# A change to a kernel

A Trainium2 kernel in raw Bass. Each change is traced through the code before it is run; then its result is given, and at the end why.

## The inputs

From the reference program:

~~~python
D_MODEL = 4096
BATCH = 1
SEQ = 256
DEPTH = 1
HGRN_HEADS = 16
HGRN_KEY_DIM = 128
HGRN_VAL_DIM = 128
HGRN_KEY_WIDTH = HGRN_HEADS * HGRN_KEY_DIM
HGRN_VAL_WIDTH = HGRN_HEADS * HGRN_VAL_DIM
CHUNK = 64
CONV_WIDTH = 2048
CONV_GROUPS = 16
CONV_K = 3
SPLIT_SIZES = (
    HGRN_KEY_WIDTH,
    HGRN_KEY_WIDTH,
    HGRN_VAL_WIDTH,
    HGRN_VAL_WIDTH,
    CONV_WIDTH,
    CONV_WIDTH,
    CONV_WIDTH,
    CONV_WIDTH,
    D_MODEL,
    D_MODEL,
)
IN_COLS = sum(SPLIT_SIZES)
EPS = 1e-6
kernel_name = "hgrn2_shortconv_gated_hybrid"
_drawn_inputs = setup_inputs
def setup_inputs(seed: int = 0) -> dict:
    key = jax.random.key(seed)
    ks = jax.random.split(key, 12)
    f32 = jnp.float32
    x = jax.random.normal(ks[0], (BATCH, SEQ, D_MODEL), f32)
    norm_w = 1.0 + 0.02 * jax.random.normal(ks[1], (DEPTH, D_MODEL), f32)
    w_in = jax.random.normal(ks[2], (DEPTH, D_MODEL, IN_COLS), f32) * D_MODEL ** -0.5
    lb_logits = 0.5 * jax.random.normal(ks[3], (DEPTH + 1, HGRN_KEY_WIDTH), f32)
    hgrn_norm_w = 1.0 + 0.02 * jax.random.normal(ks[4], (DEPTH, HGRN_VAL_DIM), f32)
    conv_w = jax.random.normal(ks[5], (DEPTH, CONV_K, CONV_WIDTH), f32) * CONV_K ** -0.5
    w_branch_a = jax.random.normal(ks[6], (DEPTH, HGRN_VAL_WIDTH, D_MODEL), f32) * HGRN_VAL_WIDTH ** -0.5
    w_branch_b = jax.random.normal(ks[7], (DEPTH, CONV_WIDTH, D_MODEL), f32) * CONV_WIDTH ** -0.5
    gate_bias = 0.01 * jax.random.normal(ks[8], (DEPTH, 2, D_MODEL), f32)
    w_out = jax.random.normal(ks[9], (DEPTH, D_MODEL, D_MODEL), f32) * D_MODEL ** -0.5
    final_norm_w = 1.0 + 0.02 * jax.random.normal(ks[10], (D_MODEL,), f32)
    return {"x": x, "norm_w": norm_w, "w_in": w_in, "lb_logits": lb_logits,
            "hgrn_norm_w": hgrn_norm_w, "conv_w": conv_w, "w_branch_a": w_branch_a,
            "w_branch_b": w_branch_b, "gate_bias": gate_bias, "w_out": w_out,
            "final_norm_w": final_norm_w}
def setup_inputs(seed=0):
    import zlib
    import numpy as np
    out = dict(_drawn_inputs(seed))
    spreads = {}
    factors = {'norm_w': 3.142, 'hgrn_norm_w': 64.0, 'gate_bias': 25.331, 'final_norm_w': 8.137}
    for name, (base, spread) in spreads.items():
        noise = np.random.default_rng([zlib.crc32(name.encode()), seed]).standard_normal(out[name].shape)
        drawn = base * np.exp(spread * noise) if base else spread * noise
        out[name] = __import__('jax').numpy.asarray(drawn.astype(out[name].dtype))
    for name, factor in factors.items():
        out[name] = (out[name] * factor).astype(out[name].dtype)
    return out
~~~

## The kernel

This version passes the check below. Parts that the changes do not touch are left out, as marked.

~~~python
import concourse.bass as bass
from concourse import mybir
from contextlib import ExitStack
F32 = mybir.dt.float32
F32R = mybir.dt.float32r
U32 = mybir.dt.uint32
ALU = mybir.AluOpType
ACT = mybir.ActivationFunctionType
AX = mybir.AxisListType
P = 128
T = 256
D = 4096
KT = D // P
BW = 2048
KB = BW // P
GW = 256
OW = 512
KC = 2
RING = 4
CD, CB = KT // KC, KB // KC
NP = BW // GW
NM = D // OW
XW = 512
XP = D // XW
XC = 1024
# ... lines 26 to 33 left out
FQ_AT, CONV_AT, MERGED_AT = 24, 2, 3
BRANCH = 2 * CD
MERGE = 2 * CD + 2 * CB
CONV_CHUNK = NP * BRANCH
MERGE_CHUNK = 2 * CONV_CHUNK
OUT_CHUNK = MERGE_CHUNK + NM * MERGE
# ... lines 40 to 42 left out
KH = KT // 2
N_SEVEN = 7
O_SEVEN = 6
M_BYTES = 33 * 1024
QRING = 11
class Plan:
    def __init__(self, kinds):
# ... lines 50 to 52 left out
        for kind in kinds:
            self.units.append((kind, seen[kind]))
            seen[kind] += 1
        sizes = [7 if kind == "S" else 4 for kind in kinds]
        self.first = [sum(sizes[:u]) for u in range(len(sizes))]
        self.blocks = sum(sizes)
        self.sevens = sevens
        self.last_seven = kinds.rindex("S")
    def last_block(self, slots):
# ... lines 62 to 73 stand in the diff
    with ctx:
        def sb(name, shape, dt=F32):
            return ctx.enter_context(nc.sbuf_tensor(name, shape, dt))
        def at(name, shape, offset, dt=F32):
            return nc.alloc_sbuf_tensor_at(name, shape, dt, offset=offset)
        def sem(name):
            return ctx.enter_context(nc.semaphore(name))
        base = (nc.sbuf_base + PERIOD - 1) // PERIOD * PERIOD
        region_u = base
        region_y = region_u + KT * 2 * T * 4
        region_r = region_y + 2 * KB * 2 * T * 4
        region_w = region_r + RING * KC * OW * 4
        region_m = region_w + RING * KC * 2 * OW * 4
        region_g = region_m + M_BYTES
        region_t = region_g + 2 * 2 * OW * 4
        region_end = region_t + 2 * (T + 2) * 4
        ctx.enter_context(nc.sbuf_tensor("arena", [P, (region_end - nc.sbuf_base + 3) // 4], F32))
# ... lines 91 to 101 stand in the diff
        WS = [QS[:, KC * i:KC * i + KC, :] for i in range(RING)]
        RAW = [RP[i // 2][:, i % 2 * KC:(i % 2 + 1) * KC, :] for i in range(RING)]
        region_v = region_m + (QRING - 2 * RING) * 2 * OW * 4
        XT = at("XT", [P, 3, N_SEVEN, P], region_m)
        SV = at("SV", [P, 3, N_SEVEN, 2 * P], region_v, F32R)
        SF32 = at("SF32", [P, 3, N_SEVEN, 2 * P], region_v)
        MB = [at(f"MB{i}", [P, 2, OW], region_m + i * 2 * OW * 4) for i in range(3)]
# ... lines 109 to 111 left out
        RB = at("RB", [P, T], region_m + 2 * NORM_TILES * T * 4 + 4 * P + 4 * T)
# ... lines 113 to 129 left out
        GA, GB = [at(n, [P, 2, OW], region_g + i * 2 * OW * 4) for i, n in enumerate(("GA", "GB"))]
# ... lines 131 to 142 left out
        ST = sb("ST", [P, 20])
        RS = sb("RS", [P, 5, 4])
        EPT = sb("EPT", [P, 1])
        HW0 = VT2[:, 48:49]
        PS = [ctx.enter_context(nc.psum_tensor(f"PS{i}", [P, 2, OW], F32)) for i in range(2)]
        QL = ctx.enter_context(nc.psum_tensor("QL", [P, 4, 512], F32))
        SC = [QL[:, 0, :], QL[:, 1, :]]
        OB, SS = QL[:, 2, :], QL[:, 3, :]
        M_DRAM = nc.dram_tensor("merged_rows", (NM, P, 2, OW), F32, kind="Internal").ap()
# ... lines 152 to 156 left out
        w_used = sem("w_used")
# ... lines 158 to 175 left out
        rms_spread = sem("rms_spread")
# ... lines 177 to 179 left out
        v_sums = sem("v_sums")
        v_hi = sem("v_hi")
        v_ready = sem("v_ready")
# ... lines 183 to 188 left out
        m_back = [sem(f"m_back{i}") for i in range(3)]
        a_out = sem("a_out")
        h_ready = sem("h_ready")
        h_done = sem("h_done")
# ... lines 193 to 208 left out
        m_turned = sem("m_turned")
        m_hi = sem("m_hi")
        m_ready = sem("m_ready")
        xr_loaded = [sem(f"xr_loaded{i}") for i in range(2)]
        h_sq = sem("h_sq")
# ... lines 214 to 219 left out
        stored = sem("stored")
        OUT_PIECES = [(0, 0, out_dve, 1), (0, 1, out_act, 1), (0, 2, out_dve, 2), (0, 3, out_act, 2),
                      (1, 0, out_dve, 3), (1, 1, out_act, 3), (1, 2, out_dve, 4), (1, 3, out_act, 4)]
        def inv_rms(b):
# ... lines 224 to 229 stand in the diff
            return [(first, head, 0)] + ([(0, count - head, head)] if count > head else [])
        block = ctx.enter_context(nc.Block())
        @block.sync
        def _(sp):
            sp.dma_start(VEC0[:, :], norm_w.rearrange("a (k p) -> (a k) p", p=P)).then_inc(gain_loaded, 16)
            def load_x(j):
                cols = slice(j * XW, (j + 1) * XW)
                sp.dma_start(XS[:, :, cols], x[0, :, cols].rearrange("(b p) c -> p b c", p=P)).then_inc(x_loaded[j], 16)
            def rows(c):
                return slice(c * KC * P, (c + 1) * KC * P)
            def load_pair(blocks, i, c, chunk, free=True):
# ... lines 241 to 243 left out
                if free:
                    sp.wait_ge(lo_ready, chunk - (RING - 1))
                dst = RAW[s][:, :, :].rearrange("p k (g c) -> p k g c", g=2)
                for k in range(KC):
                    sp.dma_start(dst[:, k, :, :], src[:, k, :, :]).then_inc(raw_loaded[s], 16)
            def load_wide(w, col, c, chunk):
                s = c % RING
                sp.wait_ge(lo_ready, chunk - (RING - 1))
                src = w[rows(c), bass.ds(col, OW)]
                sp.dma_start(RAW[s][:, :, :], src.rearrange("(k p) c -> p k c", p=P)).then_inc(raw_loaded[s], 16 * KC)
            def load_vectors():
                sp.dma_start(VEC1[0:32, :], lb_logits.rearrange("a (k p) -> (a k) p", p=P)).then_inc(vec_loaded, 16)
                sp.dma_start(VEC2[0:48, :], conv_w.rearrange("a b (k p) -> (a b k) p", p=P)).then_inc(vec_loaded, 16)
                sp.dma_start(VEC2[48:49, :], hgrn_norm_w).then_inc(vec_loaded, 16)
# ... lines 258 to 272 left out
            def load_gates(i, k, c, chunk):
                s = c % RING
                src = w_in[0][k * P:(k + 1) * P, G_A:G_A + 2 * D].rearrange("p (g c) -> p g c", c=D)
                sp.wait_ge(lo_ready, chunk - (RING - 1))
                sp.dma_start(RAW[s][:, :, :], src[:, :, bass.ds((i + 1) * OW - OW, OW)]).then_inc(raw_loaded[s], 16 * KC)
            def merge(i, first=False, last=False):
                chunk = MERGE_CHUNK + MERGE * i
                for u, (_, j) in enumerate(GATES.units):
                    for h in range(2):
                        load_gates(i, j + KH * h, 2 * u + h, chunk + 2 * u + h)
                    if u == 5 and not first:
                        sp.wait_ge(merged, i)
                        sp.dma_start(M_DRAM[bass.ds(i + 1 - 2, 1)].rearrange("o p b c -> p (o b) c"), GA[:, :, :]).then_inc(spilled, 16)
                    if u == 9:
                        if first:
                            sp.wait_ge(y_ready, 2 * NP)
                        else:
                            sp.wait_ge(spilled, 16 * i)
                        cols = bass.ds((i + 1) * OW - OW, OW)
                        sp.dma_start(GA[:, 0, :], gate_bias[0, 0, cols].partition_broadcast(P)).then_inc(bias_loaded, 16)
                        sp.dma_start(GB[:, 0, :], gate_bias[0, 1, cols].partition_broadcast(P)).then_inc(bias_loaded, 16)
                for n, w in enumerate((w_branch_a, w_branch_b)):
                    for c in range(CB):
                        load_wide(w[0], (i + 1) * OW - OW, c, chunk + 2 * CD + n * CB + c)
                        at_c = n * CB + c
                        if last:
                            for m in {3: (0, 1, 2), 9: (3,), 11: (4,), 13: (5,), 15: (6,)}.get(at_c, ()):
                                if m == 0:
# ... lines 301 to 307 stand in the diff
            merge(NM - 1, last=True)
            def load_output(k, col, c, chunk):
                s = c % RING
                sp.wait_ge(lo_ready, chunk - (RING - 1))
                src = w_out[0][k * P:(k + 1) * P, col:col + 2 * OW].rearrange("p (g c) -> p g c", c=OW)
                sp.dma_start(RAW[s][:, :, :], src).then_inc(raw_loaded[s], 16 * KC)
            squared = [4, 6, 10, 14]
            for p, (kind, n, at_chunk, _) in enumerate(OUT_PARTS):
                chunk, col = OUT_CHUNK + at_chunk, n * OW
                width = 2 * OW if kind == "S" else OW
                for c in range(2 * CD if kind == "S" else CD):
                    if kind == "S":
# ... lines 320 to 336 stand in the diff
                sp.dma_start(out[0, half * P:(half + 1) * P, cols], H[:, half, cols]).then_inc(stored, 16)
            sp.wait_ge(stored, 16 * len(OUT_PIECES))
        @block.gpsimd
        def _(pool):
            pool.memset(EPT[:, :], EPS).then_inc(consts, 1)
# ... lines 342 to 357 left out
        def _(act):
            act.wait_ge(consts, EPS_WRITTEN)
            act.activation(ST[:, 19:20], EPT[:, :], ACT.Sqrt)
            def hi(chunk, s, free=True):
                act.wait_ge(raw_loaded[s], (chunk - s) * (16 * KC // RING) + 16 * KC)
                if free:
                    act.wait_ge(w_used, chunk - (RING - 1))
# ... lines 365 to 377 left out
            def attention(a, slot):
                if slot == 1:
                    act.wait_ge(drained, 2 * a + 2)
                    act.activation(pair(SG), VG[:, :, T:2 * T], ACT.Sigmoid).then_inc(gate_g, 1)
# ... lines 382 to 389 left out
            def gates(i):
# ... lines 391 to 395 left out
                act.activation(K[:, :], PRE[:, :], ACT.Copy, scale=-1.0, bias=1.0).then_inc(gate_f, 1)
            def norm_hi(n):
                act.wait_ge(u_scaled, n + 1)
                a = NORM_TILES * n
                act.activation(U[:, a:a + NORM_TILES, 0:T], NT[n % 2][:, :, :], ACT.Copy).then_inc(u_norm_hi, 1)
            def seven_hi(n_th, count, tmp, s1):
                act.wait_ge(v_sums, n_th + 1)
                act.activation(SV[:, :, 0:count, 0:P], SF32[:, :, 0:count, P:2 * P], ACT.Copy)
                act.activation(s1, tmp[:, 2, :, :], ACT.Copy).then_inc(v_hi, 1)
            def branch(i, chunk0, a=None, first=False, is_conv=False, norm=False, scaled=False, last=False):
                for slot in range(SLOTS):
# ... lines 407 to 414 stand in the diff
                        attention(a, slot)
                    if first and slot == 3:
                        act.wait_ge(x_var, 1)
                        act.activation(ST[:, 10:12], ST[:, 8:10], ACT.Sqrt, bias=EPT[:, :], scale=1.0 / D).then_inc(x_std, 1)
# ... lines 419 to 431 left out
                    if is_conv and slot == 7:
                        act.wait_ge(w_used, chunk0 + BRANCH * i + CD)
# ... lines 434 to 438 left out
                    if is_conv and slot == 15:
                        act.wait_ge(w_used, chunk0 + BRANCH * i + 2 * CD)
# ... lines 441 to 495 left out
            def merge(i, first=False, last=False):
                chunk = MERGE_CHUNK + MERGE * i
                group = MERGE_GROUP + 4 * i
                act.wait_ge(v_ready, 1)
                product_hi(GATES, chunk, GATE_BLOCKS * i, 2 * N_SEVEN * i)
                for c in range(2 * CB + RING):
# ... lines 502 to 504 left out
                        hi(chunk + 2 * CD + c, c % RING)
                    if c == RING:
                        act.wait_ge(drained, group + 2)
# ... lines 508 to 521 stand in the diff
            merge(NM - 1, last=True)
            def squares(p, n, tiles):
                act.wait_ge(h_ready, p + 1)
                for g, tile in enumerate(tiles):
                    for b in range(2):
                        act.activation(XR[p % 2][:, b, g * OW:(g + 1) * OW], tile[:, b, :], ACT.Square,
                                       accum_out=SSQ[:, b, n + g:n + g + 1]).then_inc(h_sq, 1)
            n_s = 0
            for p, (kind, n, at_chunk, _) in enumerate(OUT_PARTS):
                chunk = OUT_CHUNK + at_chunk
                if kind == "S":
                    used = GATE_BLOCKS * NM + OUT_BLOCKS * n_s
                    sums = 2 * N_SEVEN * NM + 2 * O_SEVEN * n_s
# ... lines 535 to 541 stand in the diff
                            continue
                        if unit == "S":
                            seven(OUTPUT, chunk, used, sums, u, n_th)
                            n_th += 1
# ... lines 546 to 566 stand in the diff
                               scale=1.0 / D).then_inc(tail_std, 1)
                act.wait_ge(tail_rstd, b + 1)
                for half, c, done, _ in OUT_PIECES:
                    if half == b and done is out_act:
                        piece = H[:, b, c * XC:(c + 1) * XC]
                        act.activation(piece, piece, ACT.Copy, scale=inv_rms(b)).then_inc(out_act, 1)
        @block.vector
        def _(dve):
            def after():
                dve.drain()
# ... lines 577 to 587 left out
            dve.tensor_copy(NW[:, :], PS[0][:, 0, 0:KT]).then_inc(gain_out, 1)
            after()
            def lo(chunk, s):
                dve.wait_ge(hi_ready, chunk + 1)
                dve.tensor_tensor(WS[s][:, :, OW:2 * OW], RAW[s][:, :, :], WS[s][:, :, 0:OW],
                                  ALU.subtract).then_inc(lo_ready, 1)
            for c in range(CD):
# ... lines 595 to 599 left out
                if c % 2 == 1:
                    j = c // 2
                    piece = XS[:, 1, j * XW:(j + 1) * XW]
# ... lines 603 to 615 left out
            def rms_diagonal():
                dve.memset(ONES[:, :], 1.0)
                for b in range(2):
                    op = dve.tensor_scalar(DG[:, b * P:(b + 1) * P], IDN[:, :], inv_rms(b), None, ALU.mult)
                op.then_inc(rms_ready, 1)
            def norm_scale(n):
                k = slice(NORM_TILES * n, NORM_TILES * (n + 1))
                t = NT[n % 2][:, :, :]
                dve.wait_ge(w_used, CONV_CHUNK + BRANCH + NORM_TILES * (n + 1) // KC)
                after()
                dve.tensor_tensor(t, U[:, k, 0:T], U[:, k, T:2 * T], ALU.add)
                after()
                dve.tensor_tensor(t, t, RB[:, :].unsqueeze(1).broadcast_to([P, NORM_TILES, T]), ALU.mult).then_inc(u_scaled, 1)
            def norm_lo(n):
                k = slice(NORM_TILES * n, NORM_TILES * (n + 1))
                dve.wait_ge(u_norm_hi, n + 1)
                dve.tensor_tensor(U[:, k, T:2 * T], NT[n % 2][:, :, :], U[:, k, 0:T], ALU.subtract).then_inc(u_norm, 1)
            def seven_sums(count, tmp):
                def whole(dst, k, b):
                    cols = slice(b * P, (b + 1) * P)
                    dve.tensor_tensor(dst, U[:, k:k + count, cols], U[:, k:k + count, T + b * P:T + (b + 1) * P], ALU.add)
                x11, x21, x22 = [tmp[:, n, :, :] for n in range(3)]
                s2, s3, s4 = [SF32[:, n, 0:count, P:2 * P] for n in range(3)]
                x12 = s4
                whole(x11, 0, 0)
                whole(x12, KH, 0)
                whole(x21, 0, 1)
                whole(x22, KH, 1)
                after()
                dve.tensor_tensor(x22, x21, x22, ALU.subtract)
                dve.tensor_tensor(s3, x11, x21, ALU.subtract)
                after()
                dve.tensor_tensor(s2, x22, x11, ALU.subtract)
                after()
                dve.tensor_tensor(s4, x12, s2, ALU.add).then_inc(v_sums, 1)
            def seven_lo(n_th, count, tmp, s1, s1_lo):
# ... lines 652 to 657 stand in the diff
                dve.tensor_copy(VT1[:, :], SC[1][:, 0:32])
                dve.tensor_copy(VT2[:, :], SC[1][:, 32:81])
                after()
                dve.tensor_tensor(LT[:, 32:48], VT1[:, 0:16], VT1[:, 16:32], ALU.max)
                after()
                dve.tensor_tensor(LT[:, 0:16], VT1[:, 0:16], LT[:, 32:48], ALU.subtract)
                dve.tensor_tensor(LT[:, 16:32], VT1[:, 16:32], LT[:, 32:48], ALU.subtract).then_inc(lb_shift, 1)
# ... lines 665 to 672 left out
                dve.tensor_scalar(OMLB[:, :], LB[:, :], -1.0, 1.0, ALU.mult, ALU.add).then_inc(lb_ready, 1)
# ... lines 674 to 705 left out
            def consume(a, n):
# ... lines 707 to 716 left out
                if n == 0:
                    eye = IDN[:, :].bitcast(U32).unsqueeze(1).broadcast_to([P, 2, P])
                    banks = [b[:, 0:2 * 192].rearrange("p (g t) -> p g t", g=2) for b in (SC[0], SS)]
# ... lines 720 to 727 left out
                rows = slice(0, P - m)
# ... lines 729 to 762 left out
            def convolve(a, step, factor, u, held=False):
# ... lines 764 to 781 left out
                if step == 2:
# ... lines 783 to 787 left out
                    dve.tensor_tensor(ys[:, :, T:2 * T], CK[:, :, :], ys[:, :, 0:T], ALU.subtract).then_inc(y_ready, 1)
# ... lines 789 to 793 left out
            def branch(i, chunk0, a=None, first=False, is_conv=False, conv_of=None, norm=False, unscaled=False, last=False):
                for slot in range(SLOTS):
                    for c in (2 * slot, 2 * slot + 1):
                        if a is not None and c == 2 * slot + 1 and 2 <= slot < 10:
# ... lines 798 to 818 stand in the diff
                    if last and slot == 12:
                        seven_lo(0, N_SEVEN, XT, U[:, 0:N_SEVEN, P:T], U[:, 0:N_SEVEN, T + P:2 * T])
                    if conv_of is not None and 2 <= slot < 5:
                        convolve(conv_of, slot - 2, SC[1], SC[0])
                    if slot == 7:
                        after()
                        dve.wait_ge(w_used, chunk0 + BRANCH * i + CD)
# ... lines 826 to 840 left out
                        else:
                            scaled(GA, PS[0]).then_inc(drained, 1)
# ... lines 843 to 905 left out
            def gates_early(i):
# ... lines 907 to 916 left out
                dve.tensor_tensor(GB[:, 1, :], d, TMP[:, :], ALU.add).then_inc(drained, 1)
                after()
                dve.tensor_tensor(GA[:, 1, :], GA[:, 0, :], GB[:, 1, :], ALU.subtract)
                after()
                dve.tensor_tensor(GA[:, 0, :], GA[:, 0, :], TMP[:, :], ALU.subtract)
                after()
            def gates_late(i):
# ... lines 924 to 934 stand in the diff
                n_th = 0
                for u, (kind, _) in enumerate(GATES.units):
                    if u < AHEAD_UNITS:
                        continue
                    if kind == "S":
# ... lines 940 to 944 left out
                    if first and 2 <= u < 5:
                        convolve(NP - 1, u - 2, PS[0][:, 0, :], PS[0][:, 1, :], held=True)
                for c in range(2 * CB + RING):
                    if c == 0:
                        gates_early(i)
                    if c == 2:
# ... lines 951 to 962 stand in the diff
                        dve.tensor_tensor(GA[:, :, :], PS[0][:, :, :], GA[:, :, :], ALU.mult).then_inc(drained, 1)
                dve.wait_ge(w_used, chunk + MERGE)
                dve.wait_ge(merge_gate, 2 * i + 2)
                dve.tensor_tensor(GB[:, :, :], PS[1][:, :, :], GB[:, :, :], ALU.mult).then_inc(drained, 1)
                after()
                dve.tensor_tensor(GA[:, :, :], GA[:, :, :], GB[:, :, :], ALU.add).then_inc(merged, 1)
                after()
            merge(0, first=True)
# ... lines 971 to 982 stand in the diff
                    fw = FW[p % 2][:, g * OW:(g + 1) * OW].unsqueeze(1).broadcast_to([P, 2, OW])
                    op = dve.tensor_tensor(H[:, :, cols], tile[:, :, :], fw, ALU.mult)
                op.then_inc(h_done, 1)
                after()
            def output_early(p, n_s):
                c, d, e = PS[0][:, 1, :], PS[1][:, 0, :], PS[1][:, 1, :]
# ... lines 989 to 994 left out
                dve.tensor_tensor(GA[:, 1, :], e, GB[:, 1, :], ALU.subtract).then_inc(drained, 1)
                after()
            def output_late(chunk):
                dve.wait_ge(w_used, chunk + 2 * CD)
                dve.tensor_tensor(GA[:, :, :], QL[:, 0:2, :], GA[:, :, :], ALU.add)
                dve.tensor_tensor(GB[:, :, :], QL[:, 2:4, :], GB[:, :, :], ALU.add).then_inc(drained, 1)
# ... lines 1001 to 1003 left out
            for p, (kind, n, at_chunk, _) in enumerate(OUT_PARTS):
                chunk = OUT_CHUNK + at_chunk
                if kind == "S":
# ... lines 1007 to 1009 left out
                    for u, (unit, _) in enumerate(OUTPUT.units):
                        if u < AHEAD_UNITS:
                            continue
                        if unit == "S":
                            seven(OUTPUT, chunk, used, sums, u, n_th)
                            n_th += 1
# ... lines 1016 to 1023 stand in the diff
                            output_early(p, n_s)
# ... lines 1025 to 1047 stand in the diff
                dve.wait_ge(half_summed, b + 1)
                dve.tensor_tensor(h, PS[1][:, b, :], XR[0][:, b, 0:OW], ALU.add)
                after()
                dve.tensor_tensor_reduce(out=GB[:, b, :], in0=h, in1=h, scale=1.0, scalar=0.0, op0=ALU.mult,
                                         op1=ALU.add, accum_out=SSQ[:, b, NM - 1:NM])
                after()
                dve.tensor_reduce(ST[:, 8 + b:9 + b], SSQ[:, b, :], AX.X, ALU.add).then_inc(tail_var, 1)
# ... lines 1055 to 1059 left out
                rstd(*[ST[:, c + b:c + b + 1] for c in (12, 10, 14, 16)]).then_inc(tail_rstd, 1)
                after()
                for half, c, done, _ in OUT_PIECES:
                    if half == b and done is out_dve:
                        piece = H[:, b, c * XC:(c + 1) * XC]
                        dve.tensor_scalar(piece, piece, inv_rms(b), None, ALU.mult).then_inc(out_dve, 1)
        @block.tensor
        def _(pe):
            pe.wait_ge(consts, IDN_WRITTEN)
            pe.wait_ge(gain_loaded, 16)
            pe.transpose(PS[0][:, 0, 0:KT], VEC0[:, :], IDN[0:KT, 0:KT]).then_inc(gain_turned, 1)
# ... lines 1071 to 1141 left out
            def turn_merged(i, rows, banks):
                blocks = [rows[:, b, t * P:(t + 1) * P] for t in range(4) for b in range(2)]
                for g in range(4):
                    pe.transpose(banks[0][:, g * P:(g + 1) * P], blocks[g], IDN[:, :])
                turn(banks[1], blocks[4:], m_turned)
            def turn_vectors():
                pe.wait_ge(vec_loaded, 48)
                pe.transpose(SC[1][:, 0:32], VEC1[0:32, :], IDN[0:32, 0:32])
                pe.transpose(SC[1][:, 32:81], VEC2[0:49, :], IDN[0:49, 0:49]).then_inc(vec_turned, 1)
            def group(chunk0, n0, n_chunks, left, k_start, par, gidx, between, free=True, x_first=False, normed=False):
                if free:
                    pe.wait_ge(drained, gidx - 1)
                for c in range(n_chunks):
# ... lines 1155 to 1162 left out
                    product(par, at_chunk % RING, left[:, k_start:k_start + n_chunks * KC, :], c * KC,
                            n_chunks * KC).then_inc(w_used, 1)
                    between(at_chunk)
            def branch(i, chunk0, group0, a=None, first=False, is_conv=False, conv_of=None, norm=False):
                def between(c):
                    if a is not None:
                        attention(a, c)
                    if first and c == CD + 1:
                        turn_vectors()
                    if not is_conv and c == FQ_AT:
# ... lines 1173 to 1179 stand in the diff
                    group(chunk0 + BRANCH * i, n * CD, CD, U, 0, n, group0 + 2 * i + n, between,
                          free=not first, x_first=first and n == 0, normed=norm and n == 1)
            branch(0, 0, 0, first=True)
            with pe.Fori(1, NP) as i:
# ... lines 1184 to 1197 left out
            def plain(plan, chunk0, u, j):
                chunk, n = chunk0 + 2 * u, plan.first[u]
                final = u == len(plan.units) - 1
# ... lines 1201 to 1210 left out
            def seven(plan, chunk0, sums, u, j, n_th, s1):
# ... lines 1212 to 1216 left out
                three(QL[:, 2, :], *halves_of(KH + j, 0), n + 2, False, False).then_inc(block_used, 1)
                pe.wait_ge(t_ready, sums + (2 * n_th + 1))
                three(PS[1][:, 1, :], *s1, n + 3, start, stop).then_inc(block_used, 1)
                three(PS[1][:, 0, :], *summed(1, j), n + 4, start, stop).then_inc(block_used, 1)
                pe.wait_ge(t_ready, sums + (2 * n_th + 2))
                three(PS[0][:, 1, :], *summed(0, j), n + 5, start, stop).then_inc(block_used, 1)
                three(QL[:, 3, :], *halves_of(KH + j, 1), n + 6, False, False).then_inc(block_used, 1)
            def gates(i, first):
                pe.wait_ge(v_ready, 1)
# ... lines 1226 to 1228 left out
                for u, (kind, j) in enumerate(GATES.units):
# ... lines 1230 to 1238 left out
                    if first and u == 0:
                        turn_conv(NP - 1, PS[0][:, 0, :], PS[0][:, 1, :])
            def merge(i, first=False, last=False):
                def between(c):
                    if last and c % 2 == 1 and c >= 2 * CD + 3:
                        n = (c - 2 * CD - 3) // 2
# ... lines 1245 to 1256 stand in the diff
                group(chunk0, 2 * CD, CB, Y, 0, 0, g + 2, between)
                group(chunk0, 2 * CD + CB, CB, Y, KB, 1, g + 3, between)
            merge(0, first=True)
            with pe.Fori(1, NM - 1) as i:
                merge(i)
            merge(NM - 1, last=True)
            n_s = 0
            for p, (kind, _, at_chunk, group_at) in enumerate(OUT_PARTS[:-1]):
                chunk = OUT_CHUNK + at_chunk
                pe.wait_ge(drained, OUT_GROUP + (group_at if n_s == 2 else group_at - 1))
                if kind == "P":
                    for c in range(CD):
                        pe.wait_ge(lo_ready, chunk + c + 1)
                        product(0, c % RING, U, c * KC, KT).then_inc(w_used, 1)
                    continue
                sums = 2 * N_SEVEN * NM + 2 * O_SEVEN * n_s
# ... lines 1273 to 1282 stand in the diff
                        seven(OUTPUT, chunk, sums, u, j, n_th, (OX[:, j, 0:P], OX[:, j, P:2 * P]))
                        n_th += 1
                    else:
                        plain(OUTPUT, chunk, u, j)
# ... lines 1287 to 1293 stand in the diff
            for c in range(CD - RING):
                pe.wait_ge(lo_ready, chunk0 + c + 1)
                product(1, c % RING, U, c * KC, KT).then_inc(w_used, 1)
            for b in range(2):
# ... lines 1298 to 1319 left out
~~~

## The check

Each version is built for the chip and then run in the instruction-level simulator with its race detector on. The run must end, and the outputs must be finite and agree with the reference within bounds. A version can fail by a data race, a semaphore race, a deadlock, NaN or inf, wrong values, a read of memory that it has not written, or a refusal by the build. The simulator fills memory that was never written with NaN and refuses most reads of bytes that still belong to an earlier tile.

## Change 1, to the kernel above

~~~diff
--- before.py
+++ after.py
@@ -62,12 +62,15 @@
         return max(m for m in range(self.blocks) if m % QRING in slots)
 GATES = Plan("NNSNSNSNSNSNSNSN")
 OUTPUT = Plan("NNNSNSNNSNSNSNSN")
+TURNS = (0, 4, 1, 5, 2, 6, 3, 7)
+HALF_PAIRS = ((0, 4), (4, 2))
 GATE_BLOCKS = GATES.blocks - 1
 OUT_BLOCKS = OUTPUT.blocks - 1
 OUT_PARTS = (("S", 0, 0, 0), ("P", 2, 32, 2), ("S", 3, 48, 3), ("S", 5, 80, 5), ("P", 7, 112, 7))
+XR_COUNT = (96, 48, 192, 144, 240)
 AHEAD_UNITS = 2
 NORM_TILES = 4
-NORM_AT = {5: 0, 6: 1, 8: 2, 9: 3, 10: 4, 11: 5, 12: 6, 13: 7}
+NORM_AT = {4 + 3 * n: n for n in range(8)}
 def build(nc, x, norm_w, w_in, lb_logits, hgrn_norm_w, conv_w, w_branch_a, w_branch_b,
           gate_bias, w_out, final_norm_w, out):
     ctx = ExitStack()
@@ -91,11 +94,12 @@
         U = at("U", [P, KT, 2 * T], region_u, F32R)
         Y = at("Y", [P, 2 * KB, 2 * T], region_y, F32R)
         XS = at("XS", [P, 2, D], region_y)
-        H = at("H", [P, 2, D], region_y)
-        XR = [at(f"XR{i}", [P, 2, 2 * OW], region_y + 2 * D * 4 + i * 4 * OW * 4) for i in range(2)]
-        FW = [at(f"FW{i}", [P, 2 * OW], region_y + 3 * D * 4 + i * 2 * OW * 4) for i in range(2)]
-        OX = at("OX", [P, O_SEVEN, 2 * P], region_y + 3 * D * 4 + 4 * OW * 4, F32R)
-        YT = at("YT", [P, 3, O_SEVEN, P], region_y)
+        OX = at("OX", [P, O_SEVEN, 2 * P], region_y, F32R)
+        region_h = region_y + O_SEVEN * 2 * P * 4
+        YT = at("YT", [P, O_SEVEN, P], region_h)
+        H = at("H", [P, 2, D], region_h)
+        XR = [at(f"XR{i}", [P, 2, 2 * OW], region_h + 2 * D * 4 + i * 4 * OW * 4) for i in range(2)]
+        FW = [at(f"FW{i}", [P, 2 * OW], region_h + 3 * D * 4 + i * 2 * OW * 4) for i in range(2)]
         QS = at("QS", [P, QRING, 2 * OW], region_w, F32R)
         QF = at("QF", [P, QRING, 2 * OW], region_w)
         RP = [at(f"RP{i}", [P, 4, OW], region_r + 2 * i * KC * OW * 4) for i in range(2)]
@@ -224,6 +228,8 @@
             return ST[:, 12 + b:13 + b]
         def pair(t):
             return t[:, :].rearrange("p (t n) -> p t n", t=2)
+        def turn_banks(n):
+            return (PS[0][:, 0, :], PS[0][:, 1, :]) if n >= NM - 2 else [QL[:, 2 * (n % 2) + j, :] for j in range(2)]
         def runs(first, count):
             first %= QRING
             head = min(count, QRING - first)
@@ -301,7 +307,7 @@
                                     sp.wait_ge(w_used, chunk + 2 * CD)
                                 if m >= 3:
                                     sp.wait_ge(m_turned, m - 2)
-                                sp.dma_start(MB[m % 3][:, :, :], M_DRAM[m]).then_inc(m_back[m % 3], 16)
+                                sp.dma_start(MB[m % 3][:, :, :], M_DRAM[TURNS[m]]).then_inc(m_back[m % 3], 16)
             merge(0, first=True)
             with sp.Fori(1, NM - 1) as i:
                 merge(i)
@@ -320,17 +326,22 @@
                         load_output(OUTPUT.units[c // 2][1] + KH * (c % 2), col, c, chunk + c)
                     else:
                         load_wide(w_out[0], col, c, chunk + c)
-                    if c == (CD if kind == "S" else RING):
-                        if p == 0:
-                            sp.wait_ge(w_used, OUT_CHUNK)
-                            sp.wait_ge(v_ready, 2)
-                        if p >= 2:
-                            sp.wait_ge(h_done, p - 1)
-                            sp.wait_ge(h_sq, squared[p - 2])
-                        x_rows = x[0, :, col:col + width].rearrange("(b p) c -> p b c", p=P)
-                        sp.dma_start(XR[p % 2][:, :, 0:width], x_rows).then_inc(xr_loaded[p % 2], 16)
-                        fw = final_norm_w[col:col + width].partition_broadcast(P)
-                        sp.dma_start(FW[p % 2][:, 0:width], fw).then_inc(xr_loaded[p % 2], 16)
+                    first_piece = CD if kind == "S" else RING
+                    piece = (c - first_piece) // 2
+                    if c < first_piece or (c - first_piece) % 2 or piece >= 3 * width // OW:
+                        continue
+                    if piece == 0 and p == 0:
+                        sp.wait_ge(w_used, OUT_CHUNK)
+                        sp.wait_ge(v_ready, 3)
+                    if piece == 0 and p >= 2:
+                        sp.wait_ge(h_done, p - 1)
+                        sp.wait_ge(h_sq, squared[p - 2])
+                    g, b = piece // 3, piece % 3
+                    cols = slice(col + g * OW, col + g * OW + OW)
+                    if b < 2:
+                        sp.dma_start(XR[p % 2][:, b, g * OW:(g + 1) * OW], x[0, b * P:(b + 1) * P, cols]).then_inc(xr_loaded[p % 2], 16)
+                    else:
+                        sp.dma_start(FW[p % 2][:, g * OW:(g + 1) * OW], final_norm_w[cols].partition_broadcast(P)).then_inc(xr_loaded[p % 2], 16)
             for half, c, done, count in OUT_PIECES:
                 sp.wait_ge(done, count)
                 cols = slice(c * XC, (c + 1) * XC)
@@ -407,8 +418,8 @@
                     for c in (2 * slot, 2 * slot + 1):
                         if not (first and slot < EARLY):
                             hi(chunk0 + BRANCH * i + c + RING, c % RING)
-                    if norm and slot - 1 in NORM_AT:
-                        norm_hi(NORM_AT[slot - 1])
+                        if norm and c - 1 in NORM_AT:
+                            norm_hi(NORM_AT[c - 1])
                     if last and slot == 11:
                         seven_hi(0, N_SEVEN, XT, U[:, 0:N_SEVEN, P:T])
                     if a is not None:
@@ -508,14 +519,25 @@
                         act.activation(GA[:, :, :], GA[:, :, :], ACT.Sigmoid).then_inc(merge_gate, 1)
                         act.activation(GB[:, :, :], GB[:, :, :], ACT.Sigmoid).then_inc(merge_gate, 1)
                     if last and 6 <= c < 19 and c % 2 == 0:
-                        turned_hi((c - 6) // 2, SC if c < 18 else (PS[0][:, 0, :], PS[0][:, 1, :]))
-                    if last and c == 19:
-                        seven_hi(1, O_SEVEN, YT, OX[:, :, 0:P])
-            def turned_hi(n, banks):
+                        turned_hi((c - 6) // 2)
+                    if last and c in (10, 14):
+                        output_hi((c - 10) // 4)
+            def turned_hi(n):
                 act.wait_ge(m_turned, n + 1)
+                if n in (0, 2):
+                    first, count = HALF_PAIRS[n // 2]
+                    rows = QL[:, 0:2, :].rearrange("p b (k x) -> p (b k) x", x=T)
+                    act.activation(YT[:, first:first + count, :], rows[:, 0:count, P:T], ACT.Copy)
                 for j in range(2):
-                    op = act.activation(U[:, 4 * n + 2 * j:4 * n + 2 * j + 2, 0:T], pair(banks[j]), ACT.Copy)
+                    k = 4 * TURNS[n] + 2 * j
+                    op = act.activation(U[:, k:k + 2, 0:T], pair(turn_banks(n)[j]), ACT.Copy)
                 op.then_inc(m_hi, 1)
+            def output_hi(half):
+                first, count = HALF_PAIRS[half]
+                j = slice(first, first + count)
+                act.wait_ge(v_sums, half + 2)
+                act.activation(SV[:, :, j, 0:P], SF32[:, :, j, P:2 * P], ACT.Copy)
+                act.activation(OX[:, j, 0:P], YT[:, j, :], ACT.Copy).then_inc(v_hi, 1)
             merge(0, first=True)
             with act.Fori(1, NM - 1) as i:
                 merge(i)
@@ -535,7 +557,7 @@
                     if p == 0:
                         for h in range(2):
                             plain(OUTPUT, chunk, used, AHEAD_UNITS, h)
-                        turned_hi(NM - 1, (PS[0][:, 0, :], PS[0][:, 1, :]))
+                        turned_hi(NM - 1)
                     n_th = 0
                     for u, (unit, _) in enumerate(OUTPUT.units):
                         if u < AHEAD_UNITS + (p == 0):
@@ -546,21 +568,23 @@
                         else:
                             for h in range(2):
                                 plain(OUTPUT, chunk, used, u, h)
+                        if p > 0 and u == AHEAD_UNITS + 1:
+                            squares(*held)
                     act.wait_ge(block_used, used + (OUTPUT.first[OUTPUT.last_seven] + 6))
                     act.wait_ge(h_done, p)
                     act.activation(GB[:, 0, :], PS[0][:, 0, :], ACT.Copy).then_inc(a_out, 1)
                     for c in range(RING):
                         next_hi(OUTPUT, chunk, used, c)
-                    squares(p, n, (GA, GB))
+                    held = (p, n, (GA, GB))
                     n_s += 1
                 else:
                     final = p == len(OUT_PARTS) - 1
                     for c in range(RING, CD if final else CD + RING):
                         hi(chunk + c, c % RING)
-                    if final:
-                        act.activation(ST[:, 19:20], EPT[:, :], ACT.Sqrt)
-                    else:
-                        squares(p, n, (GA,))
+                        if c == RING + 2:
+                            squares(*held)
+                    held = (p, n, (GA,))
+            act.activation(ST[:, 19:20], EPT[:, :], ACT.Sqrt)
             for b in range(2):
                 act.wait_ge(tail_var, b + 1)
                 act.activation(ST[:, 10 + b:11 + b], ST[:, 8 + b:9 + b], ACT.Sqrt, bias=EPT[:, :],
@@ -652,6 +676,27 @@
                 dve.wait_ge(v_hi, n_th + 1)
                 dve.tensor_tensor(SV[:, :, 0:count, P:2 * P], SF32[:, :, 0:count, P:2 * P], SV[:, :, 0:count, 0:P], ALU.subtract)
                 dve.tensor_tensor(s1_lo, tmp[:, 2, :, :], s1, ALU.subtract).then_inc(v_ready, 1)
+                after()
+            def output_sums(half):
+                first, count = HALF_PAIRS[half]
+                j = slice(first, first + count)
+                near, far = [QL[:, b:b + 2, :].rearrange("p b (k x) -> p (b k) x", x=T)[:, 0:count, :] for b in (0, 2)]
+                x11, x12, x22 = near[:, :, 0:P], far[:, :, 0:P], far[:, :, P:T]
+                x21 = s1 = YT[:, j, :]
+                s2, s3, s4 = [SF32[:, n, j, P:2 * P] for n in range(3)]
+                dve.tensor_tensor(s3, x11, x21, ALU.subtract)
+                after()
+                dve.tensor_tensor(s1, x21, x22, ALU.subtract)
+                after()
+                dve.tensor_tensor(s2, s1, x11, ALU.subtract)
+                after()
+                dve.tensor_tensor(s4, x12, s2, ALU.add).then_inc(v_sums, 1)
+            def output_lo(half):
+                first, count = HALF_PAIRS[half]
+                j = slice(first, first + count)
+                dve.wait_ge(v_hi, half + 2)
+                dve.tensor_tensor(SV[:, :, j, P:2 * P], SF32[:, :, j, P:2 * P], SV[:, :, j, 0:P], ALU.subtract)
+                dve.tensor_tensor(OX[:, j, P:2 * P], YT[:, j, :], OX[:, j, 0:P], ALU.subtract).then_inc(v_ready, 1)
                 after()
             def lower_bounds():
                 dve.wait_ge(vec_turned, 1)
@@ -798,21 +843,21 @@
                             dve.wait_ge(level_done, 8 * a + slot - 1)
                         if not (first and slot < EARLY):
                             lo(chunk0 + BRANCH * i + c + RING, c % RING)
+                        if norm and c == 0:
+                            rms_diagonal()
+                        if norm and c == 3:
+                            dve.wait_ge(rms_spread, 1)
+                            dve.tensor_copy(RB[:, :], OB[:, 0:T])
+                        if norm and c - 2 in NORM_AT:
+                            norm_lo(NORM_AT[c - 2])
+                        if norm and c in NORM_AT:
+                            norm_scale(NORM_AT[c])
                     if first and slot == 3:
                         x_rms()
                     if first and slot == 10:
                         lower_bounds()
                     if a is not None:
                         attention(a, slot)
-                    if norm and slot == 1:
-                        rms_diagonal()
-                    if norm and slot == 4:
-                        dve.wait_ge(rms_spread, 1)
-                        dve.tensor_copy(RB[:, :], OB[:, 0:T])
-                    if norm and slot in NORM_AT:
-                        norm_scale(NORM_AT[slot])
-                    if norm and slot - 1 in NORM_AT:
-                        norm_lo(NORM_AT[slot - 1])
                     if last and slot == 10:
                         dve.wait_ge(w_used, MERGE_CHUNK - CD + (N_SEVEN + 1) // KC)
                         seven_sums(N_SEVEN, XT)
@@ -924,11 +969,11 @@
                 dve.wait_ge(w_used, MERGE_CHUNK + MERGE * i + 2 * CD)
                 dve.tensor_tensor(GA[:, :, :], QL[:, 0:2, :], GA[:, :, :], ALU.add)
                 dve.tensor_tensor(GB[:, :, :], QL[:, 2:4, :], GB[:, :, :], ALU.add).then_inc(drained, 1)
-            def turned_lo(n, banks):
+            def turned_lo(n):
                 dve.wait_ge(m_hi, n + 1)
                 for j in range(2):
-                    k = slice(4 * n + 2 * j, 4 * n + 2 * j + 2)
-                    op = dve.tensor_tensor(U[:, k, T:2 * T], pair(banks[j]), U[:, k, 0:T], ALU.subtract)
+                    k = 4 * TURNS[n] + 2 * j
+                    op = dve.tensor_tensor(U[:, k:k + 2, T:2 * T], pair(turn_banks(n)[j]), U[:, k:k + 2, 0:T], ALU.subtract)
                 op.then_inc(m_ready, 1)
             def merge(i, first=False, last=False):
                 chunk = MERGE_CHUNK + MERGE * i
@@ -951,12 +996,12 @@
                         gates_late(i)
                     lo(chunk + 2 * CD + c, c % RING)
                     if last and 6 <= c < 19 and c % 2 == 0:
-                        turned_lo((c - 6) // 2, SC if c < 18 else (PS[0][:, 0, :], PS[0][:, 1, :]))
-                    if last and c == 17:
-                        after()
-                        seven_sums(O_SEVEN, YT)
-                    if last and c == 19:
-                        seven_lo(1, O_SEVEN, YT, OX[:, :, 0:P], OX[:, :, P:2 * P])
+                        turned_lo((c - 6) // 2)
+                    if last and c in (9, 13):
+                        dve.wait_ge(w_used, chunk + 2 * CD + CB // 2)
+                        output_sums((c - 9) // 4)
+                    if last and c in (11, 15):
+                        output_lo((c - 11) // 4)
                     if c == CB - 1 + RING:
                         dve.wait_ge(w_used, chunk + 2 * CD + CB)
                         dve.wait_ge(merge_gate, 2 * i + 1)
@@ -971,12 +1016,12 @@
             with dve.Fori(1, NM - 1) as i:
                 merge(i)
             merge(NM - 1, last=True)
-            def finish(p, n, tiles):
-                width = OW * len(tiles)
-                dve.wait_ge(xr_loaded[p % 2], 32 * (p // 2) + 32)
+            def finish_sum(p, n, tiles):
+                dve.wait_ge(xr_loaded[p % 2], XR_COUNT[p])
                 for g, tile in enumerate(tiles):
                     op = dve.tensor_tensor(tile[:, :, :], tile[:, :, :], XR[p % 2][:, :, g * OW:(g + 1) * OW], ALU.add)
                 op.then_inc(h_ready, 1)
+            def finish_scale(p, n, tiles):
                 after()
                 for g, tile in enumerate(tiles):
                     cols = slice((n + g) * OW, (n + g + 1) * OW)
@@ -1016,8 +1061,12 @@
                         else:
                             for h in range(2):
                                 plain(OUTPUT, chunk, u, h)
+                        if p > 0 and u == AHEAD_UNITS:
+                            finish_sum(*held)
+                        if p > 0 and u == AHEAD_UNITS + 2:
+                            finish_scale(*held)
                         if p == 0 and u == AHEAD_UNITS:
-                            turned_lo(NM - 1, (PS[0][:, 0, :], PS[0][:, 1, :]))
+                            turned_lo(NM - 1)
                     for c in range(RING):
                         if c == 0:
                             dve.wait_ge(h_sq, n_sq)
@@ -1025,23 +1074,27 @@
                         if c == 2:
                             output_late(chunk)
                         lo(chunk + 2 * CD + c, c)
-                    finish(p, n, (GA, GB))
+                    held = (p, n, (GA, GB))
                     n_s += 1
                     n_sq += 4
                 else:
                     final = p == len(OUT_PARTS) - 1
                     for c in range(RING, CD if final else CD + RING):
                         lo(chunk + c, c % RING)
+                        if c == RING:
+                            finish_sum(*held)
+                        if c == RING + 2:
+                            finish_scale(*held)
                     if final:
                         break
                     dve.wait_ge(w_used, chunk + CD)
                     dve.wait_ge(h_sq, n_sq)
                     dve.tensor_copy(GA[:, :, :], PS[0][:, :, :]).then_inc(drained, 1)
                     after()
-                    finish(p, n, (GA,))
+                    held = (p, n, (GA,))
                     n_sq += 2
             dve.wait_ge(h_sq, 2 * NM - 2)
-            dve.wait_ge(xr_loaded[0], 96)
+            dve.wait_ge(xr_loaded[0], XR_COUNT[-1])
             cols = slice(D - OW, D)
             for b in range(2):
                 h = GA[:, b, :]
@@ -1173,7 +1226,7 @@
                         turn_fq(i, first)
                     if conv_of is not None and c == CONV_AT:
                         turn_conv(conv_of, SC[1], SC[0])
-                    if norm and c == CONV_AT + 1:
+                    if norm and c == CONV_AT:
                         pe.wait_ge(rms_ready, 1)
                         pe.matmul(OB[:, 0:T], ONES[:, :], DG[:, :], start=True, stop=True).then_inc(rms_spread, 1)
                 for n in range(2):
@@ -1245,12 +1298,13 @@
                         if n < NM - 1:
                             if n == 0:
                                 pe.wait_ge(drained, MERGE_GROUP + 4 * i + 2)
-                            else:
+                            if n in (2, 4):
                                 pe.wait_ge(m_ready, n)
+                                pe.wait_ge(v_sums, 1 + n // 2)
                             if n == NM - 2:
                                 pe.wait_ge(drained, OUT_GROUP - 1)
                             pe.wait_ge(m_back[n % 3], n // 3 * 16 + 16)
-                            turn_merged(n, MB[n % 3], SC if n < 6 else (PS[0][:, 0, :], PS[0][:, 1, :]))
+                            turn_merged(n, MB[n % 3], turn_banks(n))
                 gates(i, first)
                 chunk0, g = MERGE_CHUNK + MERGE * i, MERGE_GROUP + 4 * i
                 pe.wait_ge(y_ready, 2 * NP)
@@ -1273,10 +1327,10 @@
                 n_th = 0
                 for u, (unit, j) in enumerate(OUTPUT.units):
                     if p == 0:
-                        pe.wait_ge(m_ready, (j + KH) // 4 + 1)
+                        pe.wait_ge(m_ready, max(TURNS.index(j // 4), TURNS.index((j + KH) // 4)) + 1)
                     if unit == "S":
                         if n_th == 0:
-                            pe.wait_ge(v_ready, 2)
+                            pe.wait_ge(v_ready, 3)
                             pe.wait_ge(drained, OUT_GROUP + group_at)
                             if p == 0:
                                 pe.wait_ge(m_ready, NM)
@@ -1287,7 +1341,7 @@
                     if p == 0 and u == 0:
                         pe.wait_ge(merged, NM)
                         pe.wait_ge(m_ready, NM - 1)
-                        turn_merged(NM - 1, GA, (PS[0][:, 0, :], PS[0][:, 1, :]))
+                        turn_merged(NM - 1, GA, turn_banks(NM - 1))
                 n_s += 1
             chunk0 = OUT_CHUNK + CD * (NM - 1)
             pe.wait_ge(drained, OUT_GROUP + NM - 2)
~~~

### Trace

1. Inventory of the diff, in order.
- Constants: `TURNS`, `HALF_PAIRS`, `XR_COUNT`; `NORM_AT` becomes keyed by chunk, 4, 7, ..., 25.
- Layout: OX moves to region_y; YT shrinks and shares `region_h` with H; XR and FW shift.
- `turn_banks`: turns 0..5 alternate QL 0,1 and QL 2,3; turns 6 and 7 use PS[0].
- SP: M_DRAM is read in `TURNS` order; XR/FW loads are split into pieces; `v_ready` 3.
- ACT: `norm_hi` per chunk; `turned_hi` also copies YT; `output_hi` per half; `squares(*held)` delayed.
- DVE: `output_sums`, `output_lo`, per-chunk norm work, `turned_lo` by turn, `finish` split and delayed.
- PE: the rms matmul moves to chunk 2; waits around `turn_merged` change; the `m_ready` count in the output changes.

2. Layout in bytes. OX is 6·256·4 = 6144, so region_h = region_y + 6144. H is 32768, XR 2·8192, FW 2·4096, so the end is 6144 + 57344 = 63488 of the 65536 in region Y. YT covers the first 3072 bytes of H. H is first written in `finish_scale`, long after `output_lo(1)`, on the same DVE queue behind a wait on `v_hi`. OX no longer overlaps H, which suits PE's reads of OX in later "S" parts.

3. Are OX and YT written while Y still feeds PE? They occupy Y tiles 0..4 (2048 bytes each). Turn 0 is at chunk index 2·CD+3, after the product of Y tiles 6,7. PE matmuls complete in program order, as the Trainium skill states, so `act.wait_ge(m_turned, n + 1)` covers the YT copy. OX is written after `output_sums`, which waits for four chunks. Ordered.

4. Norm trips. Scale at c = 4+3n, hi at 5+3n, lo at 6+3n. n=0 needs 2 used chunks, and `lo` at c=4 already implies 5. n=7 at c=25 needs 16 against 26. If PE's second half needs tile group n at chunk 16+2n, DVE at c=6+3n needs 7+3n used chunks: n=7 gives 28 against 30. NT[n%2] is last read at c=3n and rewritten at 3n+4. RB is written at c=3 and read at c=4 behind `after()`. For the matmul, `rms_ready` comes from c=0, before PE's wait after chunk 2. No cycle here.

5. `output_sums` operands. `near` is turns 0 or 2, `far` is turns 1 or 3; `TURNS` gives tiles 0-3/16-19 and 4-7/20-23, matching tile k with KH+k. s3 = x11−x21, s1 = x21−x22, s2 = s1−x11, s4 = x12+s2 is the former algebra. Each `tensor_tensor` has one PSUM input, YT or SF32 being the other, so the one-PSUM-input rule holds.

6. Could the new waits deadlock? PE turn 2 follows merge chunk 7 and waits `m_ready` 2 and `v_sums` 2. DVE reaches c=9 with 6 chunks used, and PE has used 8. Turn 4 follows chunk 11 and waits `v_sums` 3; DVE's c=13 needs 10 of the 12 used. ACT's `output_hi(0)` at c=10 follows `turned_hi(2)`, whose turn needs only DVE c=9. `v_ready` ends at 3. These meet.

7. Bank reuse among the turns. Turns 0 and 1 go in after `drained` group+2, whose increment is on the op reading QL 2:4. Turn 2 (QL 0,1) waits for lo of turns 0 and 1 and the sums; turn 3 (QL 2,3) sits behind that wait. Turns 4 and 5 sit behind `m_ready` 4 and `v_sums` 3. Turn 6 goes to PS[0] and now waits only `drained` OUT_GROUP−1 and `m_back`; the former `pe.wait_ge(m_ready, n)` with n=6 is gone. So PE leaves the merge without knowing that turn 5 in QL 2,3 has been read.

8. Who writes QL next? The first output unit, `plain(OUTPUT, chunk, u, j)`. Its body is left out. The seven's `three(QL[:, 2, :], ..., False, False)` and `QL[:, 3, :]` neither start nor stop a group, so those groups must be started by an earlier unit; `output_late` adds all of `QL[:, 0:2, :]` and `QL[:, 2:4, :]`. The "N" units therefore accumulate into QL, unit 0 first.

9. Which waits stand before that? `drained` at OUT_GROUP−1 is DVE's c=11. Next is `m_ready`. The six "S" units appear to take j=0..5, which makes j=6 for the first "N": TURNS.index(1)=2 and TURNS.index(5)=3, so the wait is 4. The old formula gave (6+16)//4+1 = 6. With j=0 instead the new wait would be only 2. Either way turn 5, which needs 6, is uncovered.

10. Does the weight chunk close it? DVE at c=16 runs `lo(chunk + 2 * CD + c, c % RING)`, which is OUT_CHUNK+0, and only then `turned_lo(5)`. That `lo_ready` count therefore precedes the read of turn 5, while covering turn 4 at c=14. ACT likewise does `hi` of that chunk before `turned_hi(5)`. Output chunk 1, at c=17, would cover turn 5. The remaining question is whether `plain` waits for both its chunks first. Chunks are loaded and converted singly, per h, so a wait per chunk is the natural reading, but the line is unseen. With it, the first half of unit 0 overwrites QL 2,3 while ACT and DVE may still be reading the transpose. By the Trainium skill's PSUM page, a PE write and a read by another engine on one bank and quadrant collide.

11. Parts and finishing. XR[0] counts 96, then 192, then 240; XR[1] counts 48, then 144: equal to `XR_COUNT`. Pieces fit, c=16..26 for "S" and 4..8 for "P". A reload of XR waits `h_done` and `squared` (4, 6, 10). Delayed squares in part 1 at c=6 and in "S" after u=3 follow `finish_sum` at c=4 and u=2. GA and GB are overwritten after `h_sq` or `h_done`. The final total is 4+2+4+4 = 14 = 2·NM−2. These close.

12. Weighing. Layout, norm schedule, sums and held finishes hold. The exposed place is QL 2,3 between turn 5 and the first output unit, where two waits for `m_ready` 6 are removed (turn 6's and unit 0's) and no printed wait replaces them. A data race is forecast there, possible rather than certain, because `plain`'s own wait is not printed.

Verdict before the run: it fails with a data race (chance of passing: 37 in 100).

### Result

The version failed with a data race.

~~~text
PsumBankConflict: PSUM bank conflict (core 0): PE WRITE(QL) and the earlier Activation READ(QL) both use PSUM bank 6, partitions 0-31, and nothing orders them: the earlier instruction is Activation instruction #1151 and engine PE is only synchronized with Activation instructions through #1150.
Prior Instruction I-3687 : ACT Activation wait:S[m_turned]>=6 out=[dt.float32r@U_49_set+12288:[[16384, 128], [512, 2], [1, 256]]] in=[dt.float32@QL_set+1024:[[2048, 128], [1, 512]], 0, 1, 0] func=ActivationFunctionType.Copy 
Current Instruction I-11350 :  PE Matmult out=[dt.float32@QL_set+1024:[[2048, 128], [1, 512]]] in=[dt.float32r@QS_59_set+1024:[[11264, 128], [1, 512]], dt.float32r@U_49_set+3072:[[16384, 128], [1, 128]]] start_tensor_calc=True stop_tensor_calc=False tile_size=(128, 128) tile_position=(0, 0) 
~~~

## Trying a fix

Steps 8 to 10 found it. Bank 6 is `QL[:, 2, :]`; I-3687, waiting `m_turned` 6, is `turned_hi(5)`. PE's I-11350 reads `U` at 3072 = 6·512, so j=6, whose `m_ready` wait is 4. Unit 0 must wait for 6.

~~~diff
--- before.py
+++ after.py
@@ -1328,5 +1328,5 @@
                 for u, (unit, j) in enumerate(OUTPUT.units):
                     if p == 0:
-                        pe.wait_ge(m_ready, max(TURNS.index(j // 4), TURNS.index((j + KH) // 4)) + 1)
+                        pe.wait_ge(m_ready, max(NM - 2, TURNS.index(j // 4) + 1, TURNS.index((j + KH) // 4) + 1))
                     if unit == "S":
                         if n_th == 0:
~~~

`m_ready` 6 follows DVE's read of turn 5 and, through `m_hi`, ACT's, so both `QL` banks are free before unit 0. DVE reaches it at c=16; the chunk converted there needs only merge products that PE has already issued, and the former formula also waited for 6, so no deadlock is expected. Turn 7's `PS[0]` keeps its wait for 7. The risk left is a second fault in the norm schedule or the held finishes, whose bodies are partly left out. Chance of passing: 85 in 100.

The patched version passed the check.

The run confirms that raising unit 0's count to 6 removes the conflict and hides no second fault the check can see; the patched version was not run on a chip. The patch cures the fault. It gives up only the start of the output on the first four turns, and keeps turn 6 free of the wait. Restoring `pe.wait_ge(m_ready, n)` at n=6 would be another place; no run tested it.

## Why change 1 failed

Before the change, `(j + KH) // 4 + 1` gave 6, the merge's `pe.wait_ge(m_ready, n)` gave 6 for turn 6, and turn 5 lay in `SC`, QL 0 and 1.

The rule, from the message and the Trainium skill's PSUM page, is that accesses by two engines to one bank and quadrant must be ordered. By that page an overlap on a chip raises `PSUM_COLLISION` and corrupts reads. This matmul also starts a group, so an early write destroys the transpose.

The trace in hindsight. Step 10 decided it, with steps 7 and 9: turn 5's banks, the wait of 4 against 6, and a first weight chunk converted before turn 5 is read. Those steps hold. One aside in step 2 does not: "OX no longer overlaps H" implies a former overlap, but the removed lines put OX at 3·4096·4 + 4·512·4 = 57344 bytes into region Y, past FW and far past the end of H at 32768, so OX overlapped H in neither version. The recounts agree: (6+16)//4+1 = 6, and c=16 is chunk 2·CD+16 = 48 = MERGE, hence output chunk 0.

Three points rested on left-out lines or inference: j=6 for unit 0, that `plain` writes QL, and its wait per chunk. The message settles the first two. For the third it shows PE synchronized with ACT only up to the instruction before the copy, which fits a wait for the first chunk alone, though the wait itself stays unprinted. The patched version's pass agrees with steps 4 to 6 and 11, which found no fault in the norm schedule, the sums or the held finishes.

To carry over. When transposes are reordered and moved to other PSUM banks, check that the waits before the next matmul into each bank order it after every earlier reader of that bank on another engine, as well as after the writes of the tiles the matmul takes as operands.
